# A change to a kernel

A Trainium2 kernel in raw Bass. Each change is traced through the code before it is run; then its result is given, and at the end why.

## The inputs

From the reference program:

~~~python
D_MODEL = 1024
BATCH = 1
SEQ = 1024
DEPTH = 1
DEC_BATCH = 1
DEC_SEQ = 32
PAST_LEN = 1024
CHUNK = 64
N_HEADS = 16
N_KV_HEADS = 4
HEAD_DIM = 64
GROUP = N_HEADS // N_KV_HEADS
WINDOW = 128
N_BACK_CHUNKS = WINDOW // CHUNK
D_ATTN = N_HEADS * HEAD_DIM
D_KV = N_KV_HEADS * HEAD_DIM
D_LRU = D_MODEL
N_LRU_BLOCKS = 16
LRU_BLOCK = D_LRU // N_LRU_BLOCKS
LRU_C = 8.0
LRU_CONV_W = 4
D_FF = 3 * D_MODEL
FFN_CONV_W = 3
N_BRANCH = 2
D_IN = 2 * D_LRU + D_ATTN + 2 * D_KV + N_BRANCH * D_MODEL
IN_SPLITS = [D_LRU, 2 * D_LRU, 2 * D_LRU + D_ATTN, 2 * D_LRU + D_ATTN + D_KV, 2 * D_LRU + D_ATTN + 2 * D_KV]
EPS = 1e-6
NEG = -1e30
kernel_name = "hawk_swa_sink_convffn_stream"
~~~

The reference program's inputs, by name, type and shape:

~~~text
x_prompt: float32 [1, 1024, 1024]
x_sample: float32 [1, 32, 1024]
state_lru_conv: float32 [1, 1, 3, 1024]
state_lru_h: float32 [1, 1, 1024]
cache_k: float32 [1, 1, 128, 4, 64]
cache_v: float32 [1, 1, 128, 4, 64]
state_ffn_conv: float32 [1, 1, 2, 3072]
g_mix: float32 [1, 1024]
w_in: float32 [1, 1024, 5632]
b_gate: float32 [1, 2048]
w_lru_conv: float32 [1, 4, 1024]
b_lru_conv: float32 [1, 1024]
w_lru_a: float32 [1, 16, 64, 64]
b_lru_a: float32 [1, 1024]
w_lru_i: float32 [1, 16, 64, 64]
b_lru_i: float32 [1, 1024]
lru_lambda: float32 [1, 1024]
g_q: float32 [1, 64]
g_k: float32 [1, 64]
attn_sink: float32 [1, 16]
w_br_lru: float32 [1, 1024, 1024]
w_br_attn: float32 [1, 1024, 1024]
w_out: float32 [1, 1024, 1024]
g_ffn: float32 [1, 1024]
w_up: float32 [1, 1024, 6144]
w_ffn_conv: float32 [1, 3, 3072]
b_ffn_conv: float32 [1, 3072]
w_down: float32 [1, 3072, 1024]
~~~

## The kernel

This version passes the check below. Parts that the changes do not touch are left out, as marked.

~~~python
from contextlib import ExitStack
import concourse.bass as bass
import numpy as np
from concourse import mybir
F32 = mybir.dt.float32
F32R = mybir.dt.float32r
ACT = mybir.ActivationFunctionType
ALU = mybir.AluOpType
AXX = mybir.AxisListType.X
P = 128
DM, SEQ, DSEQ, PAD = 1024, 1024, 32, 4
NKV, HD, CHUNK, WIN = 4, 64, 64, 128
DFF = 3 * DM
KT = DM // P
FT = DFF // P
SMP = SEQ + PAD
T = SMP + DSEQ
CHUNKS = [(0, 354), (354, 354), (708, 352)]
NC = SEQ // CHUNK
EPS = 1e-6
LRU_HIST, FFN_HIST = 3, 2
# ... lines 22 to 24 left out
PAIR_B = PAIR_G + KT // 2
PAIR_R = PAIR_B + KT // 2
# ... lines 27 to 33 left out
def out_before(p):
    return 3 * (p if p <= PAIR_V else p - 1)
# ... lines 36 to 38 left out
Y_ACT = dict(R=out_before(PAIR_B))
Y_ACT["G0"] = Y_ACT["R"] + 3 * KT
X_DVE = dict(B=3, G0=3 + 3 * KT // 2)
X_DVE["O"] = X_DVE["G0"] + 3 * (KT - 1)
X_DVE["F"] = X_DVE["O"] + 3 * KT // 2
Y_DVE = dict(B=3, G0=3 + 3 * KT // 2)
# ... lines 45 to 50 stand in the diff
Y_END = Y_DVE["F"] + FFN_PARTS * (UP + DOWN)
VEC = {}
_at = 0
for _name, _n in (("bg_lru", KT), ("bg_att", KT), ("conv_w", 4 * KT), ("conv_b", KT), ("b_a", KT), ("b_i", KT), ("lam", KT),
                  ("g_mix", KT), ("g_ffn", KT), ("fconv_w", 3 * FT), ("fconv_b", FT), ("h0", KT), ("g_q", 1), ("g_k", 1),
                  ("sink_p", 8), ("sink_s", 4), ("conv0", LRU_HIST * KT), ("fconv0", FFN_HIST * FT)):
# ... lines 57 to 59 left out
class Count:
    def __init__(self, sem):
        self.sem, self.n, self.turns = sem, 0, []
# ... lines 63 to 67 left out
        for i, k, _ in self.turns:
# ... lines 69 to 72 left out
    def leave(self, trips):
        _, k, start = self.turns.pop()
        assert self.n - start == k, (self.n - start, k)
        self.n = start + k * trips
def build(nc, xT, W, wab, vecs, mats, kc, vc, yT, o_lconv, o_h, o_fconv, o_kp, o_ks, o_vp, o_vs):
    ctx = ExitStack()
    with ctx:
        def sem(name):
            return ctx.enter_context(nc.semaphore(name))
# ... lines 82 to 92 left out
        FULL = [P, KT, T]
        x_hi, _ = place("x_hi", FULL, F32R)
        x_lo, _ = place("x_lo", FULL, F32R)
# ... lines 96 to 98 left out
        resid = sb("resid", FULL, F32, at_c)
        sqsum = sb("sqsum", FULL, F32, at_d)
        merged = sb("merged", FULL, F32, at_e)
# ... lines 102 to 107 left out
        k_sq = [resid[:, 4, :], resid[:, 5, :]]
        kG = [merged[:, 4, :], merged[:, 7, :]]
        pt = sb("pt", [P, 2, 4 * P], F32, at_e + 6 * T * 4)
        kout = sb("kout", [P, 2, WIN + DSEQ], F32, at_e + (5 * T * 4 + 31) // 32 * 32)
        w_raw, w_hi, w_lo = [], [], []
# ... lines 113 to 119 left out
        ident, ones, bones = mat[:, 0, :], mat[:, 1, :], mat[:, 2, :]
        halfb = sb("halfb", [P, 4 * KT])
        lamc = sb("lamc", [P, 2, KT])
# ... lines 123 to 132 left out
        U = sb("U", [P, LRU_HIST + T], F32, tr)
        base[0] += gates_bytes
        FA = sb("FA", [P, T])
        FI = sb("FI", [P, T])
        FS = sb("FS", [P, T])
        XC = [sb(f"XC{i}", [P, 354]) for i in range(3)]
        wabs = sb("wabs", [P, 2, P])
        at = [tr]
        def ta(name, shape):
            size = 4 * int(np.prod(shape[1:]))
            t = sb(name, shape, F32, at[0])
            at[0] += (size + 31) // 32 * 32
            assert at[0] <= end
            return t
# ... lines 147 to 153 left out
        nrq = ta("nrq", [P, 2, 2, 2 * NC + 2])
        small = [ta(f"small{i}", [P, 6, 4]) for i in range(2)]
        at = [tr]
        GB = ta("GB", [P, FFN_HIST + T])
        GC = [ta(f"GC{i}", [P, 354]) for i in range(3)]
        GV = [ta(f"GV{i}", [P, 354]) for i in range(3)]
        at = [tr]
        nacc = ta("nacc", [P, T])
# ... lines 162 to 167 stand in the diff
        def V(name, i=0, n=1):
            a, _ = VEC[name]
            return vec[:, a + i:a + i + n]
        def VD(name, i, n=1):
            a, _ = VEC[name]
            return vec[:, bass.ds(i + a, n)]
        def row(t, k, c0, cn):
            if isinstance(k, int):
                return t[:, k, c0:c0 + cn]
            return t[:, bass.ds(k, 1), c0:c0 + cn].rearrange("p a n -> p (a n)")
        def cols(c0, n):
            return slice(c0, c0 + n) if isinstance(c0, int) else bass.ds(c0, n)
# ... lines 180 to 183 left out
        s_wab = sem("lru_gate_weights_loaded")
        wx_loaded, wy_loaded = sem("wx_loaded"), sem("wy_loaded")
        wx_ready, wy_ready = sem("wx_ready"), sem("wy_ready")
        w_hi_done = sem("w_hi_done")
        x_done, y_done = sem("x_done"), sem("y_done")
        x_act, y_act = sem("x_freed_by_act"), sem("y_freed_by_act")
        x_dve, y_dve = sem("x_freed_by_dve"), sem("y_freed_by_dve")
        act_c, dve_c = sem("act_chain"), sem("dve_chain")
# ... lines 192 to 206 stand in the diff
            sem(f"ffn_{x}") for x in ("history", "c0", "conv", "gelu", "hi", "lo"))
        s_out = sem("outputs_stored")
        s_own = [sem(f"own_{x}") for x in ("pool", "pe", "act")]
        block = ctx.enter_context(nc.Block())
        NB = NC + 1
# ... lines 212 to 234 left out
        SUMS_BANK, SUMS_COL = (6, 3), (0, 2 * P)
# ... lines 236 to 263 left out
        def _(sp):
            for n, (c0, cn) in enumerate(CHUNKS):
                for h in range(2):
                    kk = slice(h * KT // 2, (h + 1) * KT // 2)
                    sp.dma_start(resid[:, kk, c0:c0 + cn], xT[kk, :, c0:c0 + cn].rearrange("k p n -> p k n")).then_inc(s_x[2 * n + h], 16)
                if n == 1:
                    sp.dma_start(w_raw[1][:, :], W[1]).then_inc(wy_loaded, 16)
                if n == 0:
# ... lines 272 to 279 stand in the diff
                for s, (done, loaded) in enumerate(((x_done, wx_loaded), (y_done, wy_loaded))):
                    sp.wait_ge(done, i * 3 + 3)
                    sp.dma_start(w_raw[s][:, :], W[bass.ds(i * 2 + (2 + s), 1)].rearrange("a p n -> (a p) n")).then_inc(loaded, 16)
            sp.wait_ge(r_lo, START + 3 * KT)
            sp.dma_start(o_lconv, st_lconv[:, :, :, :]).then_inc(s_out, 16)
            sp.dma_start(o_h, st_h[:, :, :]).then_inc(s_out, 16)
            sp.wait_ge(f_lo, 3 * FT)
            sp.dma_start(o_fconv, st_fconv[:, :, :, :]).then_inc(s_out, 16)
            for k in range(KT):
                sp.wait_ge(x_dve if k % 2 == 0 else y_dve, (X_END if k % 2 == 0 else Y_END) - 3 * (KT // 2 - 1 - k // 2))
                sp.dma_start(yT[k], resid[:, k, :]).then_inc(s_out, 16)
            sp.wait_ge(s_out, 16 * (6 + 3 + KT))
        @block.gpsimd
        def _(pool):
            def split(p, slots=(0, 1)):
                for s in slots:
                    loaded, ready = ((wx_loaded, wx_ready), (wy_loaded, wy_ready))[s]
# ... lines 297 to 318 stand in the diff
        def _(pe):
            def chunk(s, n, hi, lo, before=None, to=None, ks=range(KT)):
                cc, cn = CHUNKS[n]
                out = bank[3 * s + n if to is None else to]
                for k in ks:
                    if before is not None:
                        before(k)
                    for j, (w, x) in enumerate(((w_hi, hi), (w_hi, lo), (w_lo, hi))):
                        last = nc.tensor.matmul(out[:, 0:cn], w[s][:, k * P:(k + 1) * P], x[:, k, cc:cc + cn],
                                                start=(k == 0 and j == 0), stop=(k == KT - 1 and j == 2))
                if ks[-1] == KT - 1:
                    last.then_inc(x_done if s == 0 else y_done, 1)
            def tile(s, i, p0, hi, lo, free=None, freed=None, before=None, after=None):
                pe.wait_ge(wx_ready if s == 0 else wy_ready, i + (p0 + 1))
                for n, (c0, cn) in enumerate(CHUNKS):
                    if free is not None:
                        pe.wait_ge(free, freed + (n - 2))
                    chunk(s, n, hi, lo, None if before is None else lambda k: before(n, k))
                    if after is not None:
                        after(n)
            def loop_tiles(p0, trips, hix, lox, hiy, loy, fx, x0, fy, y0):
                with pe.Fori(0, trips) as i:
                    tile(0, i, p0, hix, lox, fx, i * 3 + x0)
                    tile(1, i, p0, hiy, loy, fy, i * 3 + y0)
            def last_row(sem_, value):
                def before(n, k):
                    if k == KT - 1:
# ... lines 346 to 352 stand in the diff
                last.then_inc(n_ps, 1)
            def norm_spread(which, n):
                pe.wait_ge(n_dg, 3 * which + n + 1)
# ... lines 356 to 386 stand in the diff
                pe.wait_ge((x_act, y_act)[a], c + 1)
# ... lines 388 to 398 stand in the diff
                for k in range(4 * s, 4 * s + 4):
                    for j, (w, x) in enumerate(((w_hi, x_hi), (w_hi, x_lo), (w_lo, x_hi))):
                        last = nc.tensor.matmul(to[:, 0:2 * P], x[:, k, t0:t0 + P], w[s][:, (k % 4) * 2 * P:(k % 4 + 1) * 2 * P],
                                                start=(k == 0 and j == 0), stop=(k == KT - 1 and j == 2))
                return last
            def query_sums(a, b):
                for u in range(units_of(b)):
# ... lines 406 to 408 left out
                    last = nc.tensor.matmul(bank[SUMS_BANK[a]][:, at:at + 2], sq, bones[:, 0:P:HD], start=True, stop=True)
                if b == NC:
                    last.then_inc(a_qs, 1)
            def scores(g):
# ... lines 413 to 419 left out
                lo = max(0, b - 2) * CHUNK
                for u in range(units_of(b)):
                    for e in range(2):
                        rows = slice(64 * e, 64 * e + 64)
                        q = queries(q_rows[a], e, b, u)
                        if b == NC:
                            nc.tensor.matmul(bank[4 + e][:, 0:DSEQ], q, kG[a][rows, SMP:T], start=True, stop=True)
                            last = nc.tensor.matmul(bank[4 + e][:, DSEQ:DSEQ + WIN], q, kcs[rows, a, :], start=True, stop=True)
                        else:
                            n = keys_of(b)[1]
                            last = nc.tensor.matmul(bank[4 + e][:, u * 192:u * 192 + n], q, kG[a][rows, lo:lo + n], start=True, stop=True)
                last.then_inc(a_S, 1)
            def transposes(g):
# ... lines 433 to 436 left out
                for i, (c0, kn, _) in enumerate(groups_of(b)):
                    for v in range(2 * units_of(b)):
                        last = nc.tensor.transpose(bank[6 + i][0:kn, v * P:v * P + P], pr_of(b)[:, v, c0:c0 + kn], ident)
                last.then_inc(a_T, 1)
            def product(g):
# ... lines 442 to 447 left out
                for e in range(2):
                    ch = slice(a * P + 64 * e, a * P + 64 * e + 64)
                    for i, (_, kn, m) in enumerate(groups):
                        v = vcs[0:kn, ch] if m is None else vtok[0:kn, m, ch]
                        last = nc.tensor.matmul(bank[3][64 * e:64 * e + 64, 0:n], v, pt[0:kn, i, e * n:e * n + n],
                                                start=(i == 0), stop=(i == len(groups) - 1))
                last.then_inc(a_O, 1)
            def beside(s, p, n, ks):
                if ks[0] == 0:
                    if n == 0:
                        pe.wait_ge(wx_ready if s == 0 else wy_ready, p + 1)
                    if s == 1:
                        pe.wait_ge(x_act, out_before(p) + n + 1)
                    elif p == PAIR_Q1:
                        pe.wait_ge(v_free, 7 + n)
                    else:
                        pe.wait_ge(y_act, out_before(p) + n - 2)
                chunk(s, n, x_hi, x_lo, to=n, ks=ks)
            def fill(work):
# ... lines 467 to 484 stand in the diff
            for tt in range(6):
                pe.wait_ge(*((x_act, out_before(2) + tt + 1) if tt < 3 else (y_act, out_before(2) + tt - 2)))
                v_half(tt, 0)
            pe.wait_ge(wy_ready, PAIR_V + 1)
            for tt in range(3):
# ... lines 490 to 565 left out
            gated(PAIR_G0, "G0", gates_first, gates_later, last_row(r_lo, START + 3 * (KT - 1)))
            pe.wait_ge(m_lo, KT - 1)
            tile(0, 0, PAIR_O, x_hi, x_lo, x_dve, X_DVE["O"], before=last_row(m_lo, KT - 1))
            tile(1, 0, PAIR_O, x_hi, x_lo, y_dve, Y_DVE["O"])
            loop_tiles(PAIR_O + 1, KT // 2 - 2, x_hi, x_lo, x_hi, x_lo, x_dve, X_DVE["O"] + 3, y_dve, Y_DVE["O"] + 3)
            last_o = 3 * (KT // 2 - 1)
# ... lines 572 to 581 stand in the diff
                pair = f * PAIRS_PER_PART + j
                tile(0, pair, PAIR_F, x_hi, x_lo, x_act, f * UP + j * 3 + X_ACT["F"])
                tile(1, pair, PAIR_F, x_hi, x_lo, y_dve, f * (UP + DOWN) + j * 3 + Y_DVE["F"])
            def down(f):
                pe.wait_ge(f_lo, f * (3 * KT) + 3 * (KT - 1))
                pe.wait_ge(x_act, f * UP + (X_ACT["F"] + UP))
                pe.sem_inc(s_own[1], 1)
                with pe.Fori(0, KT // 2) as j:
                    pair = f * PAIRS_PER_PART + j
                    tile(0, pair, PAIR_F + KT, act_hi, act_lo, x_dve, f * DOWN + j * 3 + X_DVE["F"],
                         before=last_row(f_lo, f * (3 * KT) + 3 * (KT - 1)))
# ... lines 593 to 608 stand in the diff
            down(0)
            with pe.Fori(0, FFN_PARTS - 1) as i:
                f = i + 1
                pe.wait_ge(x_dve, f * DOWN + X_DVE["F"])
                pe.sem_inc(s_own[1], 1)
# ... lines 614 to 617 left out
        def _(act):
            A = nc.scalar.activation
            def wait(sem_, value):
                act.wait_ge(sem_, value)
                act.sem_inc(s_own[2], 1)
# ... lines 623 to 625 left out
            def norm_hi(which, n, ks=range(KT)):
                c0, cn = CHUNKS[n]
                for k in ks:
                    act.wait_ge(n_f32, KT * (3 * which + n) + k + 1)
                    A(x_hi[:, k, c0:c0 + cn], ntmp[k][:, 0:cn], ACT.Copy).then_inc(n_hi, 1)
            def squares(n):
                c0, cn = CHUNKS[n]
                for h in range(2):
                    kk = slice(h * KT // 2, (h + 1) * KT // 2)
                    act.wait_ge(s_x[2 * n + h], 16)
                    A(merged[:, kk, c0:c0 + cn], resid[:, kk, c0:c0 + cn], ACT.Square).then_inc(n_sq, 1)
            act.sem_inc(r_tanh, START)
# ... lines 638 to 652 stand in the diff
            A(halfb[:, 2 * KT:4 * KT], V("b_a", 0, 2 * KT), ACT.Copy, scale=0.5)
            def head_out(s, p, n, to, square, b):
                c0, cn = CHUNKS[n]
                act.wait_ge(x_done if s == 0 else y_done, 3 * p + n + 1)
                A(to[:, c0:c0 + cn], bank[b][:, 0:cn], ACT.Copy)
                A(square[:, c0:c0 + cn], bank[b][:, 0:cn], ACT.Square).then_inc(x_act if s == 0 else y_act, 1)
            def key_root(a, c):
                c0, cn = CHUNKS[c]
                m = 3 * a + c
                act.wait_ge(h_ps, m + 1)
                if m > 2:
                    act.wait_ge(h_rdy, m - 2)
                A(irms[:, c0:c0 + cn], bank[6 + m % 2][:, 0:cn], ACT.Sqrt, bias=epsc[:, 0:1], scale=1.0 / HD).then_inc(h_rt, 1)
# ... lines 666 to 672 left out
            def exps(g):
# ... lines 674 to 676 left out
                for v in range(nu):
                    e, u = (v // 2, v % 2) if nu == 4 else (v, 0)
                    A(pr_of(b)[:, v, at:at + keys], bank[4 + e][:, u * 192:u * 192 + keys], ACT.Exp,
                      bias=sm[:, 1, v:v + 1], scale=rq[:, a, e, 2 * b + u:2 * b + u + 1], accum_out=sm[:, 4, v:v + 1])
                act.wait_ge(a_sink, g + 1)
                A(sm[:, 3, 0:nu], sm[:, 2, 0:nu], ACT.Exp).then_inc(a_exp, 1)
            def att_hi(g):
# ... lines 684 to 686 left out
                A(c_hi[:, 4 * a:4 * a + 4, columns(b)], bank[3][:, 0:4 * cn].rearrange("p (t r) -> p r t", r=4),
                  ACT.Copy).then_inc(a_hi, 1)
            def gate_out(s, p, n):
                c0, cn = CHUNKS[n]
                j = GATES[2 * (p - PAIR_G) + s]
# ... lines 692 to 702 stand in the diff
                        r_ = 2 * (p - 1) + s
                        head_out(s, p, n, q_rows[0][:, :, r_], q_sq[0][:, :, r_], 3 * s + n)
            for tt in range(6):
                v_out(tt)
# ... lines 707 to 744 left out
            def first_gate(p0, half0):
                for n, (c0, cn) in enumerate(CHUNKS):
                    act.wait_ge(x_done, 3 * p0 + n + 1)
                    A(GG[n][:, 0:cn], bank[n][:, 0:cn], ACT.Tanh, bias=halfb[:, half0:half0 + 1], scale=0.5).then_inc(x_act, 1)
            def gates(p0, half0, stage):
                with act.Fori(0, KT - 1) as i:
                    for n, (c0, cn) in enumerate(CHUNKS):
                        wait(y_done, i * 3 + (3 * p0 + n + 1))
                        wait(x_dve, i * 3 + (X_DVE[stage] + n + 1))
                        A(GG[n][:, 0:cn], bank[3 + n][:, 0:cn], ACT.Tanh, bias=halfb[:, bass.ds(i + (half0 + 1), 1)],
                          scale=0.5).then_inc(y_act, 1)
# ... lines 756 to 781 stand in the diff
            def lru_gelu(j):
                for n, (c0, cn) in enumerate(CHUNKS):
                    wait(y_done, j * 3 + (3 * PAIR_R + n + 1))
                    A(row(sqsum, j, c0, cn), bank[3 + n][:, 0:cn], ACT.Gelu_apprx_tanh).then_inc(y_act, 1)
            def lru_hi(j):
                for n, (c0, cn) in enumerate(CHUNKS):
                    wait(r_z, j * 3 + (n + 1))
                    A(row(c_hi, j, c0, cn), FA[:, c0:c0 + cn], ACT.Copy).then_inc(r_hi, 1)
            load_wab(0)
# ... lines 791 to 813 stand in the diff
            with act.Fori(0, KT - 1) as k:
                wait(m_mrg, k * 3 + 3)
                A(row(x_hi, k, 0, T), row(merged, k, 0, T), ACT.Copy, scale=0.5).then_inc(m_hi, 1)
            for n, (c0, cn) in enumerate(CHUNKS):
                act.wait_ge(m_mrg, 3 * (KT - 1) + n + 1)
                A(row(x_hi, KT - 1, c0, cn), row(merged, KT - 1, c0, cn), ACT.Copy, scale=0.5).then_inc(m_hi, 1)
# ... lines 820 to 832 left out
            last = KT // 2 - 1
# ... lines 834 to 846 left out
            with act.Fori(0, FFN_PARTS) as f:
                with act.Fori(0, KT) as j:
# ... lines 849 to 855 left out
                    for n, (c0, cn) in enumerate(CHUNKS):
                        wait(y_dve, used + (n - 2))
                        A(GC[n][:, 0:cn], GB[:, FFN_HIST + c0:FFN_HIST + c0 + cn], ACT.Identity,
                          bias=VD("fconv_b", ft), scale=VD("fconv_w", ft * 3 + 2)).then_inc(f_c0, 1)
# ... lines 860 to 866 left out
        def _(dve):
            D = nc.vector
            ch = Count(dve_c)
            def link(ins):
                ch.inc(ins)
                dve.wait_ge(dve_c, ch.value())
            def norm_scale(which, n):
                root, y, m, t = (nst[:, i, 6 * n:6 * n + 6] for i in range(4))
                dve.wait_ge(n_rt, 3 * which + n + 1)
                link(D.reciprocal(y, root))
                D.tensor_scalar(m, bank[n][:, 0:6], -0.5 / DM, -0.5 * EPS, ALU.mult, ALU.add)
                link(D.tensor_tensor(t, y, y, ALU.mult))
                link(D.tensor_tensor(t, t, m, ALU.mult))
                link(D.scalar_tensor_tensor(y, t, 1.5, y, ALU.add, ALU.mult))
                for b in range(3):
                    last = D.tensor_scalar(dg[:, 3 * n + b, :], ident, y[:, 2 * b:2 * b + 1], None, ALU.mult)
                last.then_inc(n_dg, 1)
# ... lines 884 to 889 stand in the diff
                    D.tensor_tensor(x_lo[:, k, c0:c0 + cn], ntmp[k][:, 0:cn], x_hi[:, k, c0:c0 + cn].bitcast(F32),
# ... lines 891 to 914 stand in the diff
                c0, cn = CHUNKS[c]
                ck = slice(c0, c0 + cn)
                dve.wait_ge(h_rt, 3 * a + c + 1)
                link(D.reciprocal(irms[:, ck], irms[:, ck]))
                link(D.scalar_tensor_tensor(kG[a][:, ck], kG[a][:, ck], V("g_k"), irms[:, ck], ALU.mult, ALU.mult))
                if c == 2:
                    D.tensor_copy(kout[:, a, 0:WIN], kG[a][:, SEQ - WIN:SEQ])
                    link(D.tensor_copy(kout[:, a, WIN:WIN + DSEQ], kG[a][:, SMP:T]))
# ... lines 923 to 945 left out
            def normalise(g):
# ... lines 947 to 951 left out
                for v in range(nu):
                    last = D.tensor_scalar(pr_of(b)[:, v, at:at + keys], pr_of(b)[:, v, at:at + keys], sm[:, 5, v:v + 1], None, ALU.mult)
# ... lines 954 to 1032 left out
            def lru_history(j):
                dve.wait_ge(x_act, j * 3 + (X_ACT["R"] + 3))
                for r, c0 in enumerate((SEQ, T)):
                    D.tensor_copy(st_lconv[:, cols(j, 1), r, :].rearrange("p a n -> p (a n)"), U[:, c0:c0 + LRU_HIST])
                D.tensor_copy(U[:, SMP:SMP + LRU_HIST], VD("conv0", j * LRU_HIST, LRU_HIST)).then_inc(r_fix, 1)
            def lru_conv(j, n):
                c0, cn = CHUNKS[n]
                dve.wait_ge(r_x0, j * 3 + (n + 1))
                for tap in (2, 1, 0):
                    ins = D.scalar_tensor_tensor(XC[n][:, 0:cn], U[:, tap + c0:tap + c0 + cn], VD("conv_w", j * 4 + tap),
                                                 XC[n][:, 0:cn], ALU.mult, ALU.add)
# ... lines 1044 to 1056 stand in the diff
                D.tensor_tensor_scan(FI[:, 0:SEQ], FA[:, 0:SEQ], FI[:, 0:SEQ], 0.0, ALU.mult, ALU.add)
                D.memset(FI[:, SEQ:SMP], 0.0)
                D.tensor_tensor_scan(FI[:, SMP:T], FA[:, SMP:T], FI[:, SMP:T], VD("h0", j), ALU.mult, ALU.add).then_inc(r_h, 1)
                dve.wait_ge(r_h, j + 1)
                for r, c0 in enumerate((SEQ - 1, T - 1)):
                    D.tensor_copy(st_h[:, cols(j, 1), r:r + 1].rearrange("p a n -> p (a n)"), FI[:, c0:c0 + 1])
                for n, (c0, cn) in enumerate(CHUNKS):
                    dve.wait_ge(y_act, j * 3 + (Y_ACT["R"] + n + 1))
                    D.tensor_tensor(FA[:, c0:c0 + cn], FI[:, c0:c0 + cn], row(sqsum, j, c0, cn), ALU.mult).then_inc(r_z, 1)
            def lru_lo(j):
                for n, (c0, cn) in enumerate(CHUNKS):
                    dve.wait_ge(r_hi, j * 3 + (n + 1))
                    D.tensor_tensor(row(d_lo, j, c0, cn), FA[:, c0:c0 + cn], row(c_hi, j, c0, cn).bitcast(F32),
                                    ALU.subtract).then_inc(r_lo, 1)
            lru_history(0)
            for n in range(3):
                lru_conv(0, n)
# ... lines 1074 to 1087 stand in the diff
                c0, cn = CHUNKS[n]
                D.scalar_tensor_tensor(GV[n][:, 0:cn], GG[n][:, 0:cn], 1.0, banks[n][:, 0:cn], ALU.add, ALU.mult).then_inc(freed, 1)
                dve.wait_ge(freed, Y_DVE["G0"] + n + 1 if freed is y_dve else j * 3 + (X_DVE["G0"] + n + 1))
                D.tensor_tensor(row(merged, j, c0, cn), row(merged, j, c0, cn), GV[n][:, 0:cn], ALU.add).then_inc(m_mrg, 1)
            joins(PAIR_G0, "G0", join_lru)
# ... lines 1093 to 1129 left out
            with dve.Fori(0, FFN_PARTS) as f:
                ch.enter(f, 3 * KT)
                with dve.Fori(0, KT) as j:
# ... lines 1133 to 1139 left out
                    for n, (c0, cn) in enumerate(CHUNKS):
                        dve.wait_ge(f_c0, ft * 3 + (n + 1))
                        for tap in (1, 0):
                            ins = D.scalar_tensor_tensor(GC[n][:, 0:cn], GB[:, tap + c0:tap + c0 + cn], VD("fconv_w", ft * 3 + tap),
# ... lines 1144 to 1175 left out
    rows = cat([np.arange(HD) + HD * h for h in order])
# ... lines 1177 to 1247 left out
~~~

## The check

Each version is built for the chip and then run in the instruction-level simulator with its race detector on. The run must end, and the outputs must be finite and agree with the reference within bounds. A version can fail by a data race, a semaphore race, a deadlock, NaN or inf, wrong values, a read of memory that it has not written, or a refusal by the build. The simulator fills memory that was never written with NaN and refuses most reads of bytes that still belong to an earlier tile.

## Change 1, to the kernel above

~~~diff
--- before.py
+++ after.py
@@ -45,6 +45,10 @@
 Y_DVE["O"] = Y_DVE["G0"] + 3
 Y_DVE["F"] = Y_DVE["O"] + 3 * KT // 2
 START = 4
+POOL_ROWS = [(3, 5, 7), (1, 3, 5, 7), (1, 3, 5, 7), (), (1, 3, 5, 7), (1, 3, 5, 7)]
+def lo_done(m, k):
+    on_pool = k in POOL_ROWS[m]
+    return on_pool, sum((j in POOL_ROWS[i]) == on_pool for i in range(m + 1) for j in range(KT) if i < m or j <= k)
 NORM_BLOCKS = [(n, min(P * b, cn - P)) for n, (_, cn) in enumerate(CHUNKS) for b in range(3)]
 UP, DOWN = 3 * KT, 3 * KT // 2
 X_END = X_DVE["F"] + FFN_PARTS * DOWN
@@ -162,6 +166,7 @@
         nst = ta("nst", [P, 4, 2 * len(NORM_BLOCKS)])
         dg = ta("dg", [P, len(NORM_BLOCKS), P])
         ntmp = [ta(f"ntmp{i}", [P, 354]) for i in range(KT)]
+        zeros = ta("zeros", [P, 512])
         bankpair = [ctx.enter_context(nc.psum_tensor(f"banks{b}", [P, 2, 512], F32)) for b in range(4)]
         bank = [bankpair[b // 2][:, b % 2, :] for b in range(8)]
         XB, YB = bank[0:3], bank[3:6]
@@ -192,15 +197,16 @@
         s_eps, s_exp_lam, s_lamc = sem("eps_set"), sem("exp_lambda"), sem("lambda_ready")
         n_sq, n_acc, n_ps, n_rt, n_dg, n_bc, n_f32, n_hi, n_lo = (
             sem(f"norm_{x}") for x in ("squares", "summed", "psum", "root", "diagonals", "broadcast", "f32", "hi", "lo"))
-        n_lop, s_zero = sem("norm_lo_by_pool"), sem("zeros_set")
+        n_lop, n_accp, s_zero = sem("norm_lo_by_pool"), sem("norm_summed_by_pool"), sem("zeros_set")
+        n_part = sem("norm_partial_sums")
         h_ps, h_rt, h_rdy = (sem(f"heads_norm_{x}") for x in ("psum", "root", "ready"))
         a_sink = sem("att_sink_less_top")
         v_done, v_free = sem("v_done"), sem("v_freed")
         a_kc, a_qs, a_qrt, a_S, a_stat, a_exp, a_nrm, a_T, a_ev, a_O, a_hi, a_lo = (
             sem(f"att_{x}") for x in ("cached_k_scaled", "q_sums", "q_roots", "scores", "stats", "exp", "normalised", "transposed",
                                       "p_copied", "out", "hi", "lo"))
-        r_fix, r_x0, r_xc, r_ps, r_tanh, r_sqa, r_om, r_root, r_h, r_z, r_hi, r_lo = (
-            sem(f"lru_{x}") for x in ("history", "x0", "xc", "psum", "tanh", "a_squared", "one_minus_a2", "root", "h",
+        r_fix, r_x0, r_xc, r_ps, r_tanh, r_in, r_sqa, r_om, r_root, r_h, r_z, r_hi, r_lo = (
+            sem(f"lru_{x}") for x in ("history", "x0", "xc", "psum", "tanh", "inputs", "a_squared", "one_minus_a2", "root", "h",
                                       "z", "hi", "lo"))
         m_mrg, m_hi, m_lo = sem("merged"), sem("merged_hi"), sem("merged_lo")
         f_fix, f_c0, f_conv, f_gelu, f_hi, f_lo = (
@@ -272,8 +278,8 @@
                     sp.dma_start(mat[:, :, :], mats).then_inc(s_vec, 16)
                     sp.dma_start(vec[:, :], vecs).then_inc(s_vec, 16)
                     sp.dma_start(w_raw[0][:, :], W[0]).then_inc(wx_loaded, 16)
-            sp.wait_ge(n_lo, 3 * KT // 2)
-            sp.wait_ge(n_lop, 3 * KT // 2)
+            sp.wait_ge(n_lo, 3 * KT - sum(len(r) for r in POOL_ROWS[:3]))
+            sp.wait_ge(n_lop, sum(len(r) for r in POOL_ROWS[:3]))
             sp.dma_start(kcs[:, :, :], kc).then_inc(s_cache, 16)
             sp.dma_start(vcs[:, :], vc).then_inc(s_cache, 16)
             with sp.Fori(0, NPAIR - 1) as i:
@@ -297,22 +303,46 @@
                     pool.wait_ge(loaded, p * 16 + 16)
                     if not isinstance(p, int):
                         pool.sem_inc(s_own[0], 1)
-                    nc.gpsimd.tensor_scalar(w_hi[s][:, :], w_raw[s][:, :], 1.0, 0.0, ALU.mult, ALU.add).then_inc(w_hi_done, 1)
-                    pool.wait_ge(w_hi_done, p * 2 + (s + 1))
-                    nc.gpsimd.tensor_tensor(w_lo[s][:, :], w_raw[s][:, :], w_hi[s][:, :].bitcast(F32), ALU.subtract).then_inc(ready, 1)
-            def norm(which):
-                for n, (c0, cn) in enumerate(CHUNKS):
-                    for k in range(1, KT, 2):
-                        pool.wait_ge(n_hi, KT * (3 * which + n) + k + 1)
-                        nc.gpsimd.tensor_tensor(x_lo[:, k, c0:c0 + cn], ntmp[k][:, 0:cn],
-                                                x_hi[:, k, c0:c0 + cn].bitcast(F32), ALU.subtract).then_inc(n_lop, 1)
-            nc.gpsimd.memset(nacc[:, 0:512], 0.0).then_inc(s_zero, 1)
+                    quarters = [slice(q * DM // 4, (q + 1) * DM // 4) for q in range(4)]
+                    for q in quarters:
+                        nc.gpsimd.tensor_scalar(w_hi[s][:, q], w_raw[s][:, q], 1.0, 0.0, ALU.mult, ALU.add).then_inc(w_hi_done, 1)
+                    pool.wait_ge(w_hi_done, p * 8 + 4 * (s + 1))
+                    for q in quarters:
+                        last = nc.gpsimd.tensor_tensor(w_lo[s][:, q], w_raw[s][:, q], w_hi[s][:, q].bitcast(F32), ALU.subtract)
+                    last.then_inc(ready, 1)
+            def norm_lo(which, n, k):
+                c0, cn = CHUNKS[n]
+                pool.wait_ge(n_hi, KT * (3 * which + n) + k + 1)
+                nc.gpsimd.tensor_tensor(x_lo[:, k, c0:c0 + cn], ntmp[k][:, 0:cn],
+                                        x_hi[:, k, c0:c0 + cn].bitcast(F32), ALU.subtract).then_inc(n_lop, 1)
+            def x_sums():
+                c0, cn = CHUNKS[2]
+                ck, part = slice(c0, c0 + cn), 0
+                pool.wait_ge(n_sq, 6)
+                for half in (4, 2, 1):
+                    for k in range(half):
+                        if half == 4 and k < len(POOL_ROWS[0]):
+                            norm_lo(0, 0, POOL_ROWS[0][k])
+                        if half == 1:
+                            pool.wait_ge(n_part, 6)
+                            nc.gpsimd.tensor_tensor(nacc[:, ck], merged[:, 0, ck], merged[:, 1, ck], ALU.add).then_inc(n_accp, 1)
+                        else:
+                            if half == 2:
+                                pool.wait_ge(n_part, 4)
+                            nc.gpsimd.tensor_tensor(merged[:, k, ck], merged[:, k, ck], merged[:, k + half, ck], ALU.add).then_inc(n_part, 1)
+            nc.gpsimd.memset(zeros[:, :], 0.0).then_inc(s_zero, 1)
+            pool.wait_ge(n_acc, START + 2)
             split(0)
-            norm(0)
+            x_sums()
+            for n in (1, 2):
+                for k in POOL_ROWS[n]:
+                    norm_lo(0, n, k)
             with pool.Fori(0, PAIR_F - 1) as i:
                 split(i + 1)
             split(PAIR_F)
-            norm(1)
+            for n in (1, 2):
+                for k in POOL_ROWS[3 + n]:
+                    norm_lo(1, n, k)
             with pool.Fori(0, NPAIR - PAIR_F - 1) as i:
                 split(i + (PAIR_F + 1))
         @block.tensor
@@ -346,7 +376,6 @@
                         pe.wait_ge(sem_, value + (n + 1))
                 return before
             def norm_sums(which, n):
-                pe.wait_ge(n_acc, START + 3 * KT + n + 1)
                 for b, (_, off) in enumerate(NORM_BLOCKS[3 * n:3 * n + 3]):
                     c0 = CHUNKS[n][0] + off
                     last = nc.tensor.matmul(bank[n][:, 2 * b:2 * b + 2], nacc[:, c0:c0 + P], ones[:, 0:2], start=True, stop=True)
@@ -356,31 +385,25 @@
                 for b, (_, off) in enumerate(NORM_BLOCKS[3 * n:3 * n + 3]):
                     last = nc.tensor.matmul(bank[6 + n % 2][:, off:off + P], ones, dg[:, 3 * n + b, :], start=True, stop=True)
                 last.then_inc(n_bc, 1)
-            def normed(which, n):
+            def normed(which, n, ahead=0):
                 def before(k):
-                    done, each = (n_lo, n_lop)[k % 2], KT // 2 * (3 * which + n) + k // 2 + 1
-                    pe.wait_ge(done, each)
+                    for j in range(k, k + ahead + 1) if k == 0 else (k + ahead,) if k + ahead < KT else ():
+                        on_pool, done = lo_done(3 * which + n, j)
+                        pe.wait_ge(n_lop if on_pool else n_lo, done)
                 return before
-            def square_sums(n):
-                for h in range(2):
-                    pe.wait_ge(n_sq, 2 * n + h + 1)
-                    for k in range(h * KT // 2, (h + 1) * KT // 2):
-                        for b, (_, off) in enumerate(NORM_BLOCKS[3 * n:3 * n + 3]):
-                            c0 = CHUNKS[n][0] + off
-                            last = nc.tensor.matmul(bank[n][:, 2 * b:2 * b + 2], merged[:, k, c0:c0 + P], ones[:, 0:2],
-                                                    start=(k == 0 and b == 0), stop=(k == KT - 1 and b == 2))
-                last.then_inc(n_ps, 1)
             def warm_up(n):
                 for _ in range(n):
-                    nc.tensor.matmul(bank[7][:, 0:512], nacc[:, 0:P], nacc[:, 0:512], start=True, stop=True)
+                    nc.tensor.matmul(bank[7][:, 0:512], zeros[:, 0:P], zeros[:, :], start=True, stop=True)
             pe.wait_ge(s_zero, 1)
-            warm_up(6)
+            warm_up(7)
             pe.wait_ge(s_vec, 32)
-            square_sums(0)
+            pe.wait_ge(n_acc, START + 2)
+            norm_sums(0, 0)
             warm_up(2)
             norm_spread(0, 0)
-            square_sums(1)
             warm_up(1)
+            pe.wait_ge(n_acc, START + 3)
+            norm_sums(0, 1)
             def key_sum(a, c):
                 c0, cn = CHUNKS[c]
                 m = 3 * a + c
@@ -388,11 +411,6 @@
                 if m > 1:
                     pe.wait_ge(h_rt, m - 1)
                 nc.tensor.matmul(bank[6 + m % 2][:, 0:cn], bones, k_sq[a][:, c0:c0 + cn], start=True, stop=True).then_inc(h_ps, 1)
-            def key_sums(a):
-                def before(n, k):
-                    for c in ((0, 1) if (n, k) == (0, 0) else (2,) if (n, k) == (0, KT // 2) else ()):
-                        key_sum(a, c)
-                return before
             def v_half(tt, s):
                 t0 = tt * P if tt < SEQ // P else T - P
                 to = bank[tt % 6]
@@ -467,18 +485,21 @@
                 for (s, p, n), ks in work:
                     beside(s, p, n, ks)
             pe.wait_ge(wx_ready, 1)
-            chunk(0, 0, x_hi, x_lo, normed(0, 0))
+            chunk(0, 0, x_hi, x_lo, normed(0, 0, 2))
             norm_spread(0, 1)
             pe.wait_ge(wy_ready, 1)
             chunk(1, 0, x_hi, x_lo)
-            square_sums(2)
-            chunk(0, 1, x_hi, x_lo, normed(0, 1))
+            chunk(0, 1, x_hi, x_lo, normed(0, 1, 2))
+            pe.wait_ge(n_accp, 1)
+            norm_sums(0, 2)
+            chunk(1, 1, x_hi, x_lo)
             norm_spread(0, 2)
-            chunk(1, 1, x_hi, x_lo)
-            chunk(0, 2, x_hi, x_lo, normed(0, 2))
+            chunk(0, 2, x_hi, x_lo, normed(0, 2, 2))
             chunk(1, 2, x_hi, x_lo)
-            tile(0, 0, 1, x_hi, x_lo, x_act, out_before(1), before=key_sums(0))
-            tile(1, 0, 1, x_hi, x_lo, y_act, out_before(1), before=key_sums(1))
+            for a, c in ((0, 0), (0, 1), (0, 2), (1, 0), (1, 1)):
+                key_sum(a, c)
+            tile(0, 0, 1, x_hi, x_lo, x_act, out_before(1), before=lambda n, k: key_sum(1, 2) if (n, k) == (0, 0) else None)
+            tile(1, 0, 1, x_hi, x_lo, y_act, out_before(1))
             tile(0, 0, 2, x_hi, x_lo, x_act, out_before(2))
             tile(1, 0, 2, x_hi, x_lo, y_act, out_before(2))
             pe.wait_ge(wx_ready, PAIR_V + 1)
@@ -572,10 +593,12 @@
             tile(0, 0, PAIR_F - 1, x_hi, x_lo, x_dve, X_DVE["O"] + last_o)
             def norm_begins(n, k):
                 if (n, k) == (1, KT - 3):
+                    pe.wait_ge(n_acc, START + 3 * KT + 1)
                     norm_sums(1, 0)
                 elif (n, k) == (2, 3):
                     norm_spread(1, 0)
                 elif (n, k) == (2, KT - 1):
+                    pe.wait_ge(n_acc, START + 3 * KT + 2)
                     norm_sums(1, 1)
             tile(1, 0, PAIR_F - 1, x_hi, x_lo, y_dve, Y_DVE["O"] + last_o, before=norm_begins)
             def up(f, j):
@@ -593,16 +616,17 @@
                     tile(1, pair, PAIR_F + KT, act_hi, act_lo, y_dve, f * (UP + DOWN) + j * 3 + (Y_DVE["F"] + UP))
             pe.wait_ge(x_dve, X_DVE["F"])
             pe.wait_ge(wx_ready, PAIR_F + 1)
-            chunk(0, 0, x_hi, x_lo, normed(1, 0))
+            chunk(0, 0, x_hi, x_lo, normed(1, 0, 2))
+            pe.wait_ge(n_acc, START + 3 * KT + 3)
             norm_sums(1, 2)
             norm_spread(1, 1)
             pe.wait_ge(wy_ready, PAIR_F + 1)
             pe.wait_ge(y_dve, Y_DVE["F"])
             chunk(1, 0, x_hi, x_lo)
-            chunk(0, 1, x_hi, x_lo, normed(1, 1))
+            chunk(0, 1, x_hi, x_lo, normed(1, 1, 2))
             norm_spread(1, 2)
             chunk(1, 1, x_hi, x_lo)
-            chunk(0, 2, x_hi, x_lo, normed(1, 2))
+            chunk(0, 2, x_hi, x_lo, normed(1, 2, 2))
             chunk(1, 2, x_hi, x_lo)
             with pe.Fori(0, KT - 1) as j:
                 up(0, j + 1)
@@ -638,15 +662,14 @@
             act.wait_ge(s_eps, 1)
             A(warm[:, :], epsc[:, 0:1], ACT.Sqrt)
             squares(0)
+            squares(1)
             norm_root(0, 0)
-            squares(1)
+            squares(2)
             norm_hi(0, 0, range(0, 2))
             norm_root(0, 1)
             norm_hi(0, 0, range(2, KT))
-            squares(2)
-            norm_hi(0, 1, range(0, 4))
+            norm_hi(0, 1)
             norm_root(0, 2)
-            norm_hi(0, 1, range(4, KT))
             norm_hi(0, 2)
             act.wait_ge(s_vec, 32)
             A(halfb[:, 0:2 * KT], V("bg_lru", 0, 2 * KT), ACT.Copy, scale=0.5)
@@ -692,11 +715,12 @@
                 act.wait_ge(x_done if s == 0 else y_done, 3 * p + n + 1)
                 A(merged[:, j, c0:c0 + cn], bank[n][:, 0:cn], ACT.Tanh, bias=halfb[:, KT + j:KT + j + 1],
                   scale=0.5).then_inc(x_act if s == 0 else y_act, 1)
-            for s, n in ((0, 0), (1, 0), (0, 1), (1, 1), (0, 2), (1, 2)):
+            for s, n in ((0, 0), (1, 0), (0, 1), (1, 1), (0, 2)):
                 head_out(s, 0, n, kG[s], k_sq[s], 3 * s + n)
-            for a in range(2):
-                for c in range(3):
-                    key_root(a, c)
+            for a, c in ((0, 0), (0, 1), (0, 2), (1, 0), (1, 1)):
+                key_root(a, c)
+            head_out(1, 0, 2, kG[1], k_sq[1], 5)
+            key_root(1, 2)
             for p in (1, 2):
                 for s in range(2):
                     for n in range(3):
@@ -756,26 +780,25 @@
             def load_wab(j):
                 src = wab[j] if isinstance(j, int) else wab[bass.ds(j, 1)].rearrange("a p m n -> (a p) m n")
                 act.dma_start(wabs[:, :, :], src).then_inc(s_wab, 16)
-            def lru_u(j):
-                for n, (c0, cn) in enumerate(CHUNKS):
-                    wait(x_done, j * 3 + (3 * PAIR_R + n + 1))
-                    A(U[:, LRU_HIST + c0:LRU_HIST + c0 + cn], bank[n][:, 0:cn], ACT.Copy).then_inc(x_act, 1)
-            def lru_x0(j):
-                wait(r_fix, j + 1)
-                for n, (c0, cn) in enumerate(CHUNKS):
-                    A(XC[n][:, 0:cn], U[:, LRU_HIST + c0:LRU_HIST + c0 + cn], ACT.Identity,
-                      bias=VD("conv_b", j), scale=VD("conv_w", j * 4 + 3)).then_inc(r_x0, 1)
-            def lru_decay(j):
-                for n, (c0, cn) in enumerate(CHUNKS):
-                    ck = slice(c0, c0 + cn)
-                    wait(r_ps, j * 3 + (n + 1))
-                    A(FA[:, ck], bank[6][:, 0:cn], ACT.Tanh, bias=halfb[:, cols(j + 2 * KT, 1)], scale=0.5)
-                    A(FI[:, ck], bank[7][:, 0:cn], ACT.Tanh, bias=halfb[:, cols(j + 3 * KT, 1)], scale=0.5).then_inc(r_tanh, 1)
-                    wait(r_tanh, j * 3 + (START + n + 1))
-                    A(row(resid, j, c0, cn), FA[:, ck], ACT.Tanh, bias=lamc[:, 0, cols(j, 1)], scale=lamc[:, 0, cols(j, 1)])
-                    A(FA[:, ck], FA[:, ck], ACT.Exp, bias=lamc[:, 1, cols(j, 1)], scale=lamc[:, 1, cols(j, 1)]).then_inc(act_c, 1)
-                    wait(act_c, j * 3 + (n + 2))
-                    A(FS[:, ck], FA[:, ck], ACT.Square).then_inc(r_sqa, 1)
+            def lru_u(j, n):
+                c0, cn = CHUNKS[n]
+                wait(x_done, j * 3 + (3 * PAIR_R + n + 1))
+                A(U[:, LRU_HIST + c0:LRU_HIST + c0 + cn], bank[n][:, 0:cn], ACT.Copy).then_inc(x_act, 1)
+            def lru_x0(j, n):
+                c0, cn = CHUNKS[n]
+                A(XC[n][:, 0:cn], U[:, LRU_HIST + c0:LRU_HIST + c0 + cn], ACT.Identity,
+                  bias=VD("conv_b", j), scale=VD("conv_w", j * 4 + 3)).then_inc(r_x0, 1)
+            def lru_decay(j, n):
+                c0, cn = CHUNKS[n]
+                ck = slice(c0, c0 + cn)
+                wait(r_ps, j * 3 + (n + 1))
+                A(FA[:, ck], bank[6][:, 0:cn], ACT.Tanh, bias=halfb[:, cols(j + 2 * KT, 1)], scale=0.5)
+                A(FI[:, ck], bank[7][:, 0:cn], ACT.Tanh, bias=halfb[:, cols(j + 3 * KT, 1)], scale=0.5).then_inc(r_tanh, 1)
+                wait(r_tanh, j * 3 + (START + n + 1))
+                A(row(resid, j, c0, cn), FA[:, ck], ACT.Tanh, bias=lamc[:, 0, cols(j, 1)], scale=lamc[:, 0, cols(j, 1)])
+                A(FA[:, ck], FA[:, ck], ACT.Exp, bias=lamc[:, 1, cols(j, 1)], scale=lamc[:, 1, cols(j, 1)]).then_inc(act_c, 1)
+                wait(act_c, j * 3 + (n + 2))
+                A(FS[:, ck], FA[:, ck], ACT.Square).then_inc(r_sqa, 1)
             def lru_root(j):
                 act.wait_ge(r_om, j * 3 + 3)
                 A(FS[:, :], FS[:, :], ACT.Sqrt, scale=0.25).then_inc(r_root, 1)
@@ -791,23 +814,35 @@
             act.wait_ge(y_dve, Y_DVE["G0"])
             act.wait_ge(s_out, 16 * 6)
             act.wait_ge(s_lamc, 1)
-            lru_u(0)
-            lru_x0(0)
+            for n in range(3):
+                lru_u(0, n)
+            act.wait_ge(r_fix, 1)
+            for n in range(3):
+                lru_x0(0, n)
             lru_gelu(0)
             with act.Fori(0, KT - 1) as j:
+                wait(r_xc, j * 3 + 2)
+                lru_u(j + 1, 0)
                 wait(r_xc, j * 3 + 3)
-                lru_u(j + 1)
+                lru_u(j + 1, 1)
+                lru_u(j + 1, 2)
                 wait(r_lo, j * 3 + START)
-                lru_decay(j)
+                for n in range(3):
+                    lru_decay(j, n)
+                    if n < 2:
+                        wait(r_in, j * 3 + (n + 1))
+                        wait(r_fix, j + 2)
+                        lru_x0(j + 1, n)
                 load_wab(j + 1)
                 lru_root(j)
-                lru_x0(j + 1)
+                lru_x0(j + 1, 2)
                 lru_gelu(j + 1)
                 lru_hi(j)
             act.wait_ge(r_xc, 3 * KT)
             first_gate(PAIR_G0, 0)
             act.wait_ge(r_lo, START + 3 * (KT - 1))
-            lru_decay(KT - 1)
+            for n in range(3):
+                lru_decay(KT - 1, n)
             lru_root(KT - 1)
             lru_hi(KT - 1)
             gates(PAIR_G0, 0, "G0")
@@ -884,6 +919,7 @@
             def norm_rows(which, n, between=None):
                 (c0, cn), g = CHUNKS[n], "g_ffn" if which else "g_mix"
                 m = 3 * which + n
+                rows = [k for k in range(KT) if k not in POOL_ROWS[m]]
                 dve.wait_ge(n_bc, m + 1)
                 def lo(k):
                     dve.wait_ge(n_hi, KT * m + k + 1)
@@ -891,24 +927,39 @@
                                     ALU.subtract).then_inc(n_lo, 1)
                 for k in range(KT):
                     if m:
-                        dve.wait_ge((n_lo, n_lop)[k % 2], KT // 2 * (m - 1) + k // 2 + 1)
+                        on_pool, done = lo_done(m - 1, k)
+                        dve.wait_ge(n_lop if on_pool else n_lo, done)
                     D.scalar_tensor_tensor(ntmp[k][:, 0:cn], resid[:, k, c0:c0 + cn], V(g, k),
                                            bank[6 + n % 2][:, 0:cn], ALU.mult, ALU.mult).then_inc(n_f32, 1)
-                    if k in (2, 4, 6):
+                    if k - 2 in rows:
                         lo(k - 2)
                     if k == KT // 2 and between is not None:
                         between()
-                lo(KT - 2)
+                for k in (KT - 2, KT - 1):
+                    if k in rows:
+                        lo(k)
             dve.sem_inc(x_dve, 3)
             dve.sem_inc(y_dve, 3)
-            dve.sem_inc(n_acc, START + 3)
+            dve.sem_inc(n_acc, START + 1)
             dve.sem_inc(r_lo, START)
             D.memset(epsc[:, 0:1], EPS)
             D.memset(epsc[:, 1:2], HD * EPS).then_inc(s_eps, 1)
             dve.wait_ge(s_vec, 32)
+            def x_sums(n):
+                c0, cn = CHUNKS[n]
+                ck = slice(c0, c0 + cn)
+                for h in range(2):
+                    r = h * KT // 2
+                    dve.wait_ge(n_sq, 2 * n + h + 1)
+                    link(D.tensor_tensor(merged[:, r:r + 2, ck], merged[:, r:r + 2, ck], merged[:, r + 2:r + 4, ck], ALU.add))
+                    link(D.tensor_tensor(merged[:, r, ck], merged[:, r, ck], merged[:, r + 1, ck], ALU.add))
+                D.tensor_tensor(nacc[:, ck], merged[:, 0, ck], merged[:, KT // 2, ck], ALU.add).then_inc(n_acc, 1)
+            x_sums(0)
             norm_scale(0, 0)
+            x_sums(1)
             norm_rows(0, 0, lambda: norm_scale(0, 1))
-            norm_rows(0, 1, lambda: norm_scale(0, 2))
+            norm_rows(0, 1)
+            norm_scale(0, 2)
             norm_rows(0, 2)
             link(D.tensor_scalar(negsink[:, :], V("sink_p", 0, 12), -1.0, None, ALU.mult))
             def key_norm(a, c):
@@ -1044,13 +1095,13 @@
                     if tap:
                         link(ins)
                 ins.then_inc(r_xc, 1)
-            def lru_inputs(j):
-                for n, (c0, cn) in enumerate(CHUNKS):
-                    ck = slice(c0, c0 + cn)
-                    dve.wait_ge(r_tanh, j * 3 + (START + n + 1))
-                    D.scalar_tensor_tensor(FI[:, ck], FI[:, ck], 1.0, XC[n][:, 0:cn], ALU.add, ALU.mult)
-                    dve.wait_ge(r_sqa, j * 3 + (n + 1))
-                    D.scalar_tensor_tensor(FS[:, ck], FS[:, ck], 1.0, row(resid, j, c0, cn), ALU.add, ALU.mult).then_inc(r_om, 1)
+            def lru_inputs(j, n):
+                c0, cn = CHUNKS[n]
+                ck = slice(c0, c0 + cn)
+                dve.wait_ge(r_tanh, j * 3 + (START + n + 1))
+                D.scalar_tensor_tensor(FI[:, ck], FI[:, ck], 1.0, XC[n][:, 0:cn], ALU.add, ALU.mult).then_inc(r_in, 1)
+                dve.wait_ge(r_sqa, j * 3 + (n + 1))
+                D.scalar_tensor_tensor(FS[:, ck], FS[:, ck], 1.0, row(resid, j, c0, cn), ALU.add, ALU.mult).then_inc(r_om, 1)
             def lru_scan(j):
                 dve.wait_ge(r_root, j + 1)
                 link(D.tensor_tensor(FI[:, :], FI[:, :], FS[:, :], ALU.mult))
@@ -1074,14 +1125,16 @@
             with dve.Fori(0, KT - 1) as j:
                 ch.enter(j, 2 * 3 + 1)
                 lru_history(j + 1)
-                lru_inputs(j)
+                for n in range(3):
+                    lru_inputs(j, n)
+                    if n < 2:
+                        lru_conv(j + 1, n)
                 lru_scan(j)
-                lru_conv(j + 1, 0)
+                lru_conv(j + 1, 2)
                 lru_lo(j)
-                lru_conv(j + 1, 1)
-                lru_conv(j + 1, 2)
                 ch.leave(KT - 1)
-            lru_inputs(KT - 1)
+            for n in range(3):
+                lru_inputs(KT - 1, n)
             lru_scan(KT - 1)
             lru_lo(KT - 1)
             def join_lru(j, n, banks, freed):
~~~

### Trace

1. The diff, hunk by hunk.
- Constants: `POOL_ROWS`, `lo_done`.
- Scratch: `zeros` [P,512] added after `ntmp`.
- Semaphores: `n_accp`, `n_part`, `r_in`.
- SP: the waits before the `kcs`/`vcs` loads get new counts.
- Pool: `split` in quarters (`w_hi_done` 8 per pair), `norm_lo` per row, `x_sums` on chunk 2 of `merged`, `memset` moved from `nacc` to `zeros`, a new wait on `n_acc`.
- PE: `norm_sums` loses its wait and callers gain one; `square_sums` goes; `normed` looks two rows ahead; the start and the key sums are reordered.
- ACT: squares, `norm_hi`, heads and key roots reordered; LRU helpers take a chunk.
- DVE: `x_sums(n)` for chunks 0 and 1, `norm_rows` by `POOL_ROWS`, `norm_scale(0, 2)` later, LRU convolutions interleaved.

2. Counts of `lo_done`. For m=0 Pool owns rows 3,5,7 and DVE 0,1,2,4,6. DVE issues `lo(k - 2)` at k=2..7 for rows 0,1,2,4, then 6 from the tail loop, in rising order. Pool rows rise too. The totals after three chunks are 11 on Pool and 24-11=13 on DVE, which are the SP waits. For m=3 Pool owns nothing; DVE issues 0..5 then 6,7, and `lo_done(3, 7)` is 13+8=21. The Pool loop over n in (1, 2) matches `POOL_ROWS[4:6]`. `ntmp[k]` is rewritten only after `lo_done(m - 1, k)`. The counts agree. `normed(…, 2)` waits rows 0..2 at k=0, then k+2 up to 7, so every row is waited before use.

3. `n_acc`. DVE adds START+1=5, then `x_sums(0)` makes 6 and `x_sums(1)` 7. PE waits 6 and 7; Pool waits 6. The base for the second norm is still START+3=7, so its waits of 29, 30 and 31, now at the three `norm_sums(1, …)` calls, keep their meaning. All increments are DVE's. No other increment can meet these waits.

4. DVE sums. Each half waits `n_sq` 2n+h+1, adds rows r..r+1 with r+2..r+3, links, adds r with r+1, links, and the last add reads rows 0 and 4. Every same-engine dependence has a `dve_c` wait, which the Trainium skill's VectorE page says is needed since the drain does not make a read-after-write safe.

5. Pool sums. Are the dependences held? `n_sq` 6 covers chunk 2. Half 4 makes `n_part` 4; half 2 waits 4 and makes 6; half 1 waits 6 and writes `nacc[708:1060]`, then `n_accp` 1, which PE awaits. DVE never touches chunk 2 of `merged`. Later `kG` writes there follow `x_done`, hence PE's wait on `n_accp`. All rows are summed once, so the value matches the removed matmul sums.

6. Can the start deadlock? ACT: squares 0, 1, root 0, squares 2, rows 0-1 of hi, root 1. Root 1 needs `n_ps` 2, from PE `norm_sums(0, 1)` after `norm_spread(0, 0)`, which needs `n_dg` 1 from `norm_scale(0, 0)`. DVE then runs `x_sums(1)` before `norm_rows(0, 0)`, so 7 arrives. At k=2,3 DVE needs `n_hi` 1 and 2, given before root 1; at k=4 it needs `n_hi` 3, after root 1, which needs nothing later from DVE. `norm_scale(0, 1)` then has `n_rt` 2.
Pool's `norm_lo(0, 0, 3)` inside `x_sums` needs `n_hi` 4, which follows. PE's chunk(0,1) needs Pool rows of chunk 1, issued after `x_sums`. `norm_rows(0, 1)` finishes without root 2; ACT finishes `norm_hi(0, 1)`, PE does `norm_sums(0, 2)`, then root 2, `norm_scale(0, 2)`, and the spread after chunk(1,1). No cycle.

7. PSUM. `norm_sums(0, 2)` writes bank 2; DVE reads it before `n_dg` 3, which PE awaits before chunk(0,2). Spread 2 writes bank 6, read by `norm_rows(0, 0)`, which precedes `norm_scale(0, 2)` on DVE. The warm-up in bank 7 comes before spread 1 on the same queue. Bank × quadrant collisions, an error by the skill's PSUM page, find no overlapping pair here.

8. `zeros`: Pool memsets it, `s_zero` 1, and PE waits before the first read. It lies at tr+20672 (4256+288+4608+11520), ending 22720; `end` is in lines left out, so the space total cannot be formed. Could the `vcs` DMA land there during a warm-up? SP waits all 24 lo rows, the last of which follow spread 2 and so all warm-ups. Closed.

9. `split` in quarters: s=0 waits 8p+4, s=1 8p+8, against four increments each. `last.then_inc(ready)` sits on the last quarter. By the GPSIMD page an instruction completes when all eight cores finish, and each core does its share in order, so earlier quarters are done. The reads of `w_hi` follow the wait.

10. Keys. PE issues sums m=0..4, needing `x_act` 3, `y_act` 2, `h_rt` up to 3. ACT has made five heads before the roots, so no sum waits on a later head. Root m=3 needs `h_rdy` 1 and m=4 needs 2, from DVE. Head (1,2) follows, `y_act` 3, and PE's sum m=5 in tile(0,0,1) needs `h_rt` 4 and `y_act` 3. The tile's waits for banks 0..5 use the same counts. Banks 6 and 7 are free because chunk(0,2) waited DVE's last rows.

11. LRU, early `lru_u(j+1, 0)`. It writes `U[3:357]`. Conv (j,1) reads from column 354; `r_xc` 3j+2 covers convs 0 and 1. Chunk 1 writes `U[357:711]`, overlapping conv 2's 708..710; the wait of 3j+3 covers it.

12. `lru_x0(j+1, n)` overwrites `XC[n]`. Readers: PE's gates, done by `r_ps` 3j+n+1 inside `lru_decay`, and DVE's `FI` product, done by `r_in` 3j+n+1. `U` and the history come through `r_fix` j+2, which itself waited all three `x_act`. For n=2, `lru_root` waits `r_om` 3j+3, after that `FI` product on DVE.

13. Order of the loop, j=0, a middle one and 6: DVE history(j+1), inputs(j,0), conv(j+1,0) needing `r_x0` 3j+4, given after `r_in` 3j+1; the same for 1; inputs 2; scan needs `r_root`; conv 2 needs x0 issued after root; lo needs `r_hi`, after gelu(j+1). ACT never waits something behind these. Links: 3×2+1=7, equal to `ch.enter`. `wabs` reloads after all three `r_ps`. PE's gate loop is left out; its visible interfaces keep their totals.

14. Weighing. The riskiest new accesses are the early `U` and `XC` overwrites; `wait(r_xc, j * 3 + 2)` and `wait(r_in, …)` close them. What remains is the unseen `end` and unseen users of `n_lo`/`n_lop`. The version is expected to pass.

Verdict before the run: it passes the check (chance of passing: 84 in 100).

### Result

The version passed the check. It also gave the right result on a Trainium2 chip.

## Why change 1 passed

A near version deadlocked:

~~~text
DeadlockException: Deadlock detected!
simulate(): machine quiescent with 17 timeline(s) still parked — deadlock:
  core 0 I-132: parked on SemWait { wait: SyncWait { sync_type: semaphore, id: 136, ant_name: Some("norm_lo_by_pool"), wait_mode: sem_ge_imm, wait_value: Some(12), wait_reg: None }, receive_overhead_ns: 0 }
  core 0 I-254: parked on SemWait { wait: SyncWait { sync_type: semaphore, id: 111, ant_name: Some("wx_loaded"), wait_mode: sem_ge_reg, wait_value: None, wait_reg: Some("Pool_tmp_251") }, receive_overhead_ns: 8 }
[cut]
~~~

From that version to this one:

~~~diff
--- before.py
+++ after.py
@@ -279,6 +279,6 @@
                     sp.dma_start(vec[:, :], vecs).then_inc(s_vec, 16)
                     sp.dma_start(w_raw[0][:, :], W[0]).then_inc(wx_loaded, 16)
-            sp.wait_ge(n_lo, 3 * KT // 2)
-            sp.wait_ge(n_lop, 3 * KT // 2)
+            sp.wait_ge(n_lo, 3 * KT - sum(len(r) for r in POOL_ROWS[:3]))
+            sp.wait_ge(n_lop, sum(len(r) for r in POOL_ROWS[:3]))
             sp.dma_start(kcs[:, :, :], kc).then_inc(s_cache, 16)
             sp.dma_start(vcs[:, :], vc).then_inc(s_cache, 16)
~~~

The easiest place to break is the pair of waits that SP makes before it loads `kcs` and `vcs`. The change moves low-part rows between Pool and DVE, so the old even split no longer holds. `POOL_ROWS[:3]` gives Pool 3 + 4 + 4 = 11 rows in the first norm and leaves DVE 24 - 11 = 13. The passing version derives both waits from `POOL_ROWS`, so they are 13 on `n_lo` and 11 on `n_lop`.

The near version kept `3 * KT // 2`, which is 12, on both. The message shows an instruction parked on `norm_lo_by_pool` with `wait_value: Some(12)`. Pool can add a twelfth increment only in the second norm, which follows its loop over `PAIR_F - 1` pairs. That loop needs weights which SP issues only after this wait. The second parked entry, on `wx_loaded` with a `Pool_tmp_251` register, is that loop: its first trip needs 32, and SP has issued only `W[0]` on that semaphore. Each waits for the other.

The rule comes from the code's own counts; the message confirms it. The 12 on `n_lo` was also one short of 13, so it did not cover DVE's last row; no run shows what that alone would do (not run).

The trace in hindsight. The forecast was right. Step 2 decided it: it counted 11 rows on Pool and 13 on DVE and matched them to the SP waits, the very counts that the near version got wrong. Step 6 covers the other start-up cycle and steps 11 to 13 the early `U` and `XC` writes; recounted, they hold. Step 5's "DVE never touches chunk 2 of `merged`" is too wide: it holds while Pool sums, but `key_norm` on DVE later writes `kG`, which is rows 4 and 7 of `merged`, and the `kG[1]` heads follow `y_done`, not `x_done`; both come after PE's wait on `n_accp`, so the conclusion stands. Step 3's "All increments are DVE's" rests partly on left-out lines for the second norm, step 8 leaves `end` open, and step 13 leaves PE's gate loop open. The build and the simulator run settle the space and the ending for this version; the separate chip run gave the right result.

To carry over. When a change moves rows from one engine to another, recount every wait on each engine's semaphore, including those of a third queue such as the DMA issuer, and check whether the missing increment comes only after work that this queue feeds.
